# A change to a kernel

A Trainium2 kernel in Tile for eight cores. Each change is traced through the code before it is run; then its result is given, and at the end why.

## The inputs

From the reference program:

~~~python
D_MODEL = 1024
BATCH = 1
SEQ = 512
DEPTH = 1
EPS = 1e-6
POOL_WINDOWS = (2, 4, 8, 16)
POOL_GROUPS = 4
POOL_WIDTH = D_MODEL // 2
POOL_GROUP_DIM = POOL_WIDTH // POOL_GROUPS
DN_HEADS = 8
DN_HEAD_DIM = 128
DN_WIDTH = DN_HEADS * DN_HEAD_DIM
CONV_WIDTH = 4
CHUNK = 64
PEER_HEADS = 8
N_KEYS = 128
N_EXPERTS = N_KEYS * N_KEYS
PEER_TOPK = 16
PEER_HALF = 128
PEER_QUERY_DIM = 2 * PEER_HALF
PEER_BLOCK = 64
SPLIT_POINTS = (
    POOL_WIDTH,
    POOL_WIDTH + 3 * DN_WIDTH,
    POOL_WIDTH + 4 * DN_WIDTH,
    POOL_WIDTH + 4 * DN_WIDTH + DN_HEADS,
    POOL_WIDTH + 4 * DN_WIDTH + 2 * DN_HEADS,
    POOL_WIDTH + 4 * DN_WIDTH + 2 * DN_HEADS + D_MODEL,
)
IN_COLS = POOL_WIDTH + 4 * DN_WIDTH + 2 * DN_HEADS + 2 * D_MODEL
kernel_name = "hybrid_pool_deltanet_peer_block"
_drawn_inputs = setup_float32
def setup_float32(seed: int = 0) -> dict:
    key = jax.random.key(0)
    ks = jax.random.split(key, 20)
    f32 = jnp.float32
    def nrm(k, shape, scale):
        return scale * jax.random.normal(k, shape, f32)
    def gain(k, shape):
        return 1.0 + 0.05 * jax.random.normal(k, shape, f32)
    dt = jnp.exp(jax.random.uniform(ks[7], (DEPTH, DN_HEADS), f32, math.log(1e-3), math.log(1e-1)))
    dt_bias = dt + jnp.log(-jnp.expm1(-dt))
    a_log = jnp.log(jax.random.uniform(ks[8], (DEPTH, DN_HEADS), f32, 1.0, 16.0))
    return {
        "x": jax.random.normal(ks[0], (BATCH, SEQ, D_MODEL), f32),
        "mix_norm_w": gain(ks[1], (DEPTH, D_MODEL)),
        "w_in": nrm(ks[2], (DEPTH, D_MODEL, IN_COLS), D_MODEL ** -0.5),
        "pool_w": nrm(ks[3], (DEPTH, POOL_GROUPS, POOL_GROUP_DIM, POOL_GROUP_DIM), POOL_GROUP_DIM ** -0.5),
        "pool_scale": 1.0 + 0.1 * jax.random.normal(ks[4], (DEPTH, POOL_WIDTH), f32),
        "conv_w": nrm(ks[5], (DEPTH, CONV_WIDTH, 3 * DN_WIDTH), CONV_WIDTH ** -0.5),
        "a_log": a_log,
        "dt_bias": dt_bias,
        "dn_norm_w": gain(ks[6], (DEPTH, DN_HEAD_DIM)),
        "w_pool_up": nrm(ks[9], (DEPTH, POOL_WIDTH, D_MODEL), POOL_WIDTH ** -0.5),
        "w_dn_up": nrm(ks[10], (DEPTH, DN_WIDTH, D_MODEL), DN_WIDTH ** -0.5),
        "w_mix_out": nrm(ks[11], (DEPTH, D_MODEL, D_MODEL), D_MODEL ** -0.5),
        "ffn_norm_w": gain(ks[12], (DEPTH, D_MODEL)),
        "peer_w_query": nrm(ks[13], (DEPTH, D_MODEL, PEER_HEADS * PEER_QUERY_DIM), D_MODEL ** -0.5),
        "peer_keys_1": nrm(ks[14], (DEPTH, PEER_HEADS, N_KEYS, PEER_HALF), PEER_HALF ** -0.5),
        "peer_keys_2": nrm(ks[15], (DEPTH, PEER_HEADS, N_KEYS, PEER_HALF), PEER_HALF ** -0.5),
        "peer_down": nrm(ks[16], (DEPTH, N_EXPERTS, D_MODEL), D_MODEL ** -0.5),
        "peer_up": nrm(ks[17], (DEPTH, N_EXPERTS, D_MODEL), PEER_HEADS ** -0.5),
        "final_norm_w": gain(ks[18], (D_MODEL,)),
    }
def setup_float32(seed=0):
    import zlib
    import numpy as np
    out = dict(_drawn_inputs(seed))
    spreads = {}
    factors = {}
    for name, (base, spread) in spreads.items():
        noise = np.random.default_rng([zlib.crc32(name.encode()), seed]).standard_normal(out[name].shape)
        drawn = base * np.exp(spread * noise) if base else spread * noise
        out[name] = __import__('jax').numpy.asarray(drawn.astype(out[name].dtype))
    for name, factor in factors.items():
        out[name] = (out[name] * factor).astype(out[name].dtype)
    return out
def setup_inputs():
    return {k: jnp.asarray(v).astype(jnp.bfloat16) for k, v in setup_float32(0).items()}
~~~

## The kernel

This version passes the check below. Parts that the changes do not touch are left out, as marked.

~~~python
from collections import deque
import ml_dtypes
import numpy as np
import concourse.bass as bass
import concourse.tile as tile
from concourse import mybir
from concourse.kernels.custom_comms.mesh import tile_mesh_einops_device
F32 = mybir.dt.float32
BF = mybir.dt.bfloat16
U32 = mybir.dt.uint32
ALU = mybir.AluOpType
ACT = mybir.ActivationFunctionType
AX = mybir.AxisListType
ET = mybir.EngineType
NC = 8
GROUPS = [list(range(NC))]
T = 512
D = 1024
TO = T // NC
EPS = 1e-6
NEG = -3.0e38
RECTS = ((0, 1, 16), (1, 1, 8), (2, 2, 5), (4, 4, 3), (8, 8, 1))
NCAND = sum(n * m for _, n, m in RECTS)
LEVELS = (2, 4, 8, 16, 32, 64, 128)
def input_shard_spec():
    return {}
def const_tables():
    i = np.arange(128)
    def bd(b):
        return (i[:, None] // b == i[None, :] // b).astype(np.float32)
# ... lines 31 to 44 left out
    return (pt.astype(ml_dtypes.bfloat16), np.concatenate(cb, 1).astype(ml_dtypes.bfloat16),
            np.concatenate(cf, 1).astype(np.float32), sel.astype(ml_dtypes.bfloat16))
def kernel(tc: tile.TileContext, ins: dict, outs: list) -> None:
    with tc.manual_schedule(engines={ET.PE, ET.Activation, ET.DVE}):
        body(tc, ins, outs)
def body(tc, ins, outs):
# ... lines 51 to 53 left out
    V, S, G, PE = nc.vector, nc.scalar, nc.gpsimd, nc.tensor
# ... lines 55 to 62 left out
    with tc.tile_pool(name="cst", bufs=1) as cst, \
         tc.tile_pool(name="ps", bufs=5, space=bass.MemoryType.PSUM) as psp, \
         tc.tile_pool(name="ps2", bufs=3, space=bass.MemoryType.PSUM) as psq:
        def pst(shape=(128, 512), dt=F32):
            return psp.tile(list(shape), dt, name="ps", tag="ps")
        s2 = tc.tile_pool(name="s2", bufs=1, side="right")
        s2p = s2.__enter__()
        e1_cm = tc.tile_pool(name="e1", bufs=1, side="right")
        e1 = e1_cm.__enter__()
        sw = tc.tile_pool(name="sw", bufs=1, side="right")
        swp = sw.__enter__()
        ep_cm = tc.tile_pool(name="ep", bufs=1)
        ep = ep_cm.__enter__()
        ident = cst.tile([128, 128], BF, name="ident")
        ones_b = cst.tile([128, 512], BF, name="ones_b")
        ones_m = ones_b[:, 0:128]
        V.memset(ones_b[:], 1.0)
        rows = e1.tile([8, 128], BF, name="rows")
        rowc = e1.tile([12, 128], BF, name="rowc")
        rows2 = e1.tile([21, 128], BF, name="rows2")
        x_sb = e1.tile([128, 4, D], BF, name="x_sb", tag="x_sb")
        wh = {key: e1.tile([128, 8, n], BF, name="wh", tag=f"wh{key}")
              for key, n in (("K", 128), ("V", 128), ("Q", 128), ("Z", 128), ("0", 128), ("1", 128), ("P", 66))}
        adt = ep.tile([128, 2], BF, name="adt")
        S.dma_start(out=rows[:], in_=ins["mix_norm_w"][0].rearrange("(k p) -> k p", p=128))
# ... lines 88 to 90 left out
        with tc.manual_schedule(engines={ET.Pool}):
# ... lines 92 to 96 left out
            Pz = ep.tile([128, 7, 4, 64], F32, name="Pz")
        S.preload_act_table_set("natural_log_exp_and_others")
        HB = 512
        def ldw(key, c, o=0, n=128):
            nc.sync.dma_start(out=wh[key][:, :, o:o + n], in_=w_in[:, :, bass.ds(c, n)])
        ldw("P", pid * 64, 0, 64)
# ... lines 103 to 105 left out
        cf = ep.tile([128, 2, 128], F32, name="cf")
# ... lines 107 to 111 left out
        mk = ep.tile([128, 7, 128], BF, name="mk")
# ... lines 113 to 117 left out
        ptab = ep.tile([128, 3, 128], BF, name="ptab")
# ... lines 119 to 123 left out
        downT = cst.tile([128, 8, 16, 128], BF, name="downT")
        hT = cst.tile([128, 8, TO], F32, name="hT")
        x2 = cst.tile([128, 8, 8, TO], BF, name="x2")
        xn2 = cst.tile([128, 8, TO], BF, name="xn2")
        eps_t = cst.tile([128, 1], F32, name="eps_t")
        epq = cst.tile([128, 1], F32, name="epq")
        e16 = cst.tile([128, 1], F32, name="e16")
        wq = cst.tile([128, 8, 256], BF, name="wq")
        keysT = cst.tile([128, 2, 128], BF, name="keysT")
        sel = cst.tile([128, TO], BF, name="sel")
# ... lines 134 to 136 left out
        TT = [ep.tile([128, 384], BF, name=f"TT{n}") for n in range(4)]
        Tm = [t_[:, 0:128] for t_ in TT]
        Tt = [t_[:, 128:256] for t_ in TT]
        dnup = swp.tile([128, 8, D], BF, name="dnup")
        plup = swp.tile([128, 4, D], BF, name="plup")
        plw = swp.tile([64, 8, 128], BF, name="plw")
        mixw = swp.tile([128, 8, D], BF, name="mixw")
        xo = s2p.tile([TO, D], BF, name="xo")
        kst = s2p.tile([128, 2, 128], BF, name="kst")
        dn_d = ins["peer_down"][0].rearrange("(a b) d -> a b d", b=128)
        dsts = {}
        def load_dn(q4, ap):
            nc.sync.dma_start(out=ap, in_=dn_d[:, bass.ds(pid * 16 + q4, 1), :].rearrange("a b d -> a (b d)"))
            dsts[q4] = ap
        def load_early():
            nc.sync.dma_start(out=dnup[:], in_=ins["w_dn_up"][0].rearrange("(k p) n -> p k n", p=128))
            nc.sync.dma_start(out=mixw[:], in_=ins["w_mix_out"][0].rearrange("(k p) n -> p k n", p=128))
            xa = e1.tile([128, 4, D], BF, name="xa", tag="x_sb")
            for q4 in range(4):
                load_dn(q4, xa[:, q4, :])
            nc.sync.dma_start(out=wq[:], in_=ins["peer_w_query"][0].rearrange("(k p) n -> p k n", p=128)[:, :, bass.ds(pid * 256, 256)])
        def load_wh(keys):
            for key in keys:
                t_ = e1.tile([128, 8, 128], BF, name="xw", tag=f"wh{key}")
                V.memset(t_[0:1, 0, 0:2], 0.0)
                load_dn(4 + "KQVZ01".index(key), t_[:].rearrange("p k c -> p (k c)"))
# ... lines 163 to 169 left out
        nxt_unit = [0]
        def bg(n, engs="VA", pool="q", lag=1):
            for u in range(n):
                if nxt_unit[0] >= 32:
                    break
                q4, hh = divmod(nxt_unit[0], 2)
                dst = dsts[q4]
                if pool == "q":
                    p = psq.tile([128, 4, 128], BF, name="psd", tag="psd")
                else:
                    p = pst([128, 4, 128], BF)
                for k in range(4):
                    kk = 4 * hh + k
                    PE.transpose(p[:, k, :], dst[:, kk * 128:(kk + 1) * 128], ident[:])
                def evac(e, p=p, q4=q4, hh=hh):
                    (V.tensor_copy if e == "V" else S.copy)(downT[:, 4 * hh:4 * hh + 4, q4, :], p[:])
                pend.append((evac, engs[nxt_unit[0] % len(engs)]))
                nxt_unit[0] += 1
                while len(pend) > lag:
                    f, e = pend.popleft()
                    f(e)
        def bg_flush():
            while pend:
                f, e = pend.popleft()
                f(e)
        def warm(n, pool="q"):
            for _ in range(n):
                p = pst() if pool == "p" else psq.tile([128, 512], F32, name="psd", tag="psd")
                PE.matmul(p[:], ones_m, ones_b[:], start=True, stop=True)
        vecs = e1.tile([128, 8], F32, name="vecs")
        vecc = e1.tile([128, 12], F32, name="vecc")
        vec2 = cst.tile([128, 21], F32, name="vec2")
        ss1 = e1.tile([128, 4], F32, name="ss1")
        rs1 = e1.tile([128, 4], F32, name="rs1")
        mh = ep.tile([128, 4], F32, name="mh")
        V.memset(mh[:], -0.5)
        xT = ep.tile([128, 8, T], BF, name="xT")
        pre = ep.tile([128, 3, T + 4], BF, name="pre")
        V.memset(pre[:, :, 0:4], 0.0)
        bin1 = ep.tile([128, 8, 3, TO], BF, name="bin1")
        bout1 = s2p.tile([128, 8, 3, TO], BF, name="bout1")
        V.memset(bin1[64:128, :, 2, :], 0.0)
        def ssq(i, a):
            junk = ep.tile([128, D], BF, name="junk", tag="scr", bufs=2)
            if a:
                act(junk[:], x_sb[:, i, :], ACT.Square, accum_out=ss1[:, i:i + 1])
            else:
                V.scalar_tensor_tensor(junk[:], x_sb[:, i, :], 1.0, x_sb[:, i, :], ALU.mult, ALU.mult,
                                       accum_out=ss1[:, i:i + 1])
        xb = {}
        def xtr(i):
            half, i2 = divmod(i, 2)
            for kk in range(2):
                if i2 == 0:
                    xb[half, kk] = pst([128, 4, 256], BF)
                for k in range(4):
                    PE.transpose(xb[half, kk][:, k, i2 * 128:(i2 + 1) * 128],
                                 x_sb[:, i, (4 * kk + k) * 128:(4 * kk + k + 1) * 128], ident[:])
        def xevac(half, engs="VAVAVAVA", o=0):
            for e, kx in zip(engs, (0, 4, 1, 5, 2, 6, 3, 7)[o:]):
                dst = xT[:, kx, half * 256:(half + 1) * 256]
                src = xb[half, kx // 4][:, kx % 4, :]
                if e == "V":
                    V.tensor_scalar(dst, src, vecs[:, kx:kx + 1], None, ALU.mult)
                else:
                    act(dst, src, ACT.Copy, scale=vecs[:, kx:kx + 1])
        def rows_t(src, n, dst):
            p = psq.tile([128, n], BF, name="psd", tag="psd")
            PE.transpose(p[:], src[:], ident[:n, :n])
            V.tensor_copy(dst[:], p[:])
        def rs_of(i, n=1):
            act(rs1[:, i:i + n], ss1[:, i:i + n], ACT.Ln, scale=1.0 / D, bias=eps_t[:])
            act(rs1[:, i:i + n], rs1[:, i:i + n], ACT.Exp, scale=-0.5)
        def scale_x(i, eng):
            eng.tensor_scalar(x_sb[:, i, :], x_sb[:, i, :], rs1[:, i:i + 1], 0.0, ALU.mult, ALU.add)
# ... lines 245 to 267 left out
        diag = ep.tile([128, 12, 128], BF, name="diag")
        def build_diag(j, eng):
            eng.tensor_tensor(diag[:, 4 * j:4 * j + 4, :], ident[:].unsqueeze(1).to_broadcast([128, 4, 128]),
                              vecc[:, 4 * j:4 * j + 4].unsqueeze(2).to_broadcast([128, 4, 128]), ALU.mult)
        load_early()
        bag = {}
        pba = pst([128, 4, 66])
        def pba_mm(n):
            for k in range(8):
                PE.matmul(pba[:, n, :], xT[:, k, n * 128:(n + 1) * 128], wh["P"][:, k, :], start=k == 0, stop=k == 7)
        def proj_items(key, wkey, pool=None):
            def one(k):
                if k == 0:
                    bag[key] = pst([128, T]) if pool else psq.tile([128, T], F32, name="psd", tag="psd")
                PE.matmul(bag[key][:], wh[wkey][:, k, :], xT[:, k, :], start=k == 0, stop=k == 7)
            return [lambda k=k: one(k) for k in range(8)]
        def conv_items(key, j, pool=None):
            def one(t):
                if t == 0:
                    bag[key] = pst([128, T]) if pool else psq.tile([128, T], F32, name="psd", tag="psd")
                PE.matmul(bag[key][:], diag[:, 4 * j + t, :], pre[:, j, 1 + t:1 + t + T], start=t == 0, stop=t == 3)
            return [lambda t=t: one(t) for t in range(4)]
        def run(fs):
            for f in fs:
                f()
        warm(2)
        pba_mm(0)
        pba_mm(1)
        warm(2)
        rows_t(rowc, 12, vecc)
        build_diag(1, G)
# ... lines 299 to 302 left out
        adf = ep.tile([128, 2], F32, name="adf")
        plT = ep.tile([128, 4, 64], BF, name="plT")
        beta = ep.tile([128, 4], F32, name="beta")
        al = ep.tile([128, 4], F32, name="al")
        ab = ep.tile([128, 4], F32, name="ab")
        gg = ep.tile([128, 4], F32, name="gg")
        ea = ep.tile([128, 1], F32, name="ea")
        V.tensor_copy(adf[:], adt[:])
        V.tensor_scalar(al[:], pba[:, :, 65], adf[:, 1:2], None, ALU.add)
        V.scalar_tensor_tensor(ab[:], al[:], -1.0, al[:], ALU.mult, ALU.min)
        run(proj_items("k", "K", 1))
# ... lines 314 to 317 left out
        S.preload_act_table_set("exp_and_others")
        def evac_pre(j, p):
            V.tensor_copy(pre[:, j, 4:], p[:])
        def f2(name):
            return ep.tile([128, T], F32, name=name, tag="f2", bufs=4)
        def tanh_half(p):
            th = f2("th")
            act(th[:], p[:], ACT.Tanh, scale=0.5)
            return th
        QT = ep.tile([128, T], BF, name="QT")
        KT = ep.tile([128, T], BF, name="KT")
        VT = ep.tile([128, T], BF, name="VT")
# ... lines 330 to 332 left out
        V.tensor_copy(gbc[:].rearrange("p (n c) -> p n c", n=4), gg[:].unsqueeze(2).to_broadcast([128, 4, 128]))
        evac_pre(1, bag["k"])
        V.tensor_copy(plT[:], pba[:, :, 0:64])
        V.tensor_scalar(beta[:], beta[:], 1.0, None, ALU.add)
        V.reciprocal(beta[:], beta[:])
        pgc = psq.tile([128, 4], F32, name="psd", tag="psd")
        PE.matmul(pgc[:], triu_f, gg[:], start=True, stop=True)
        pgb = pst()
        for n in range(4):
            PE.matmul(pgb[:, n * 128:(n + 1) * 128], gbc[:, n * 128:(n + 1) * 128], triu_f, start=True, stop=True)
        run(conv_items("ck", 1, 1))
        pck = bag["ck"]
        qi = proj_items("q", "Q")
        run(qi[0:6])
        vi = proj_items("v", "V")
        ngc = ep.tile([128, 4], F32, name="ngc")
        V.tensor_scalar(ngc[:], pgc[:], -1.0, None, ALU.mult)
        Eu = f2("Eu")
        Eb = ep.tile([128, T], BF, name="Eb")
# ... lines 352 to 357 left out
        egc = ep.tile([128, T], BF, name="egc")
        glast = ep.tile([128, 4], F32, name="glast")
        sqk = ep.tile([128, T], BF, name="sqk", tag="sq", bufs=2)
        act(sqk[:], KT[:], ACT.Square)
        pkk = pst()
        for n in range(4):
            c = slice(n * 128, (n + 1) * 128)
            PE.matmul(pkk[:, c], KT[:, c], KT[:, c], start=True, stop=True)
        run(qi[6:8])
        run(vi[0:4])
        pks = pst([128, 4])
        for n in range(4):
            PE.matmul(pks[:, n:n + 1], sqk[:, n * 128:(n + 1) * 128], ones_b[:, 0:1], start=True, stop=True)
        def m4(a):
            return a.unsqueeze(1).to_broadcast([128, 4, 128])
        def v4(a):
            return a.rearrange("p (n c) -> p n c", c=128)
        Lt = ep.tile([128, T], BF, name="Lt")
        Lof = ep.tile([128, 7, T], BF, name="Lof")
        V.tensor_tensor(Lt[:], pkk[:], Eb[:], ALU.mult)
        ksum = ep.tile([128, 4], F32, name="ksum")
        r2k = ep.tile([128, 4], F32, name="r2k")
        nb2 = ep.tile([128, 4], F32, name="nb2")
        rk = ep.tile([128, 4], F32, name="rk")
        vsc = ep.tile([128, 4], F32, name="vsc")
        def lof(eng, li):
            eng.tensor_tensor(v4(Lof[:, li, :]), v4(Lt[:]), m4(mk[:, li, :]), ALU.mult)
        lof(V, 0)
        for li in range(2, 7):
            lof(G, li)
        act(egc[:], pgb[:], ACT.Exp)
        V.tensor_scalar(ksum[:], pks[:], 4.0 * EPS, None, ALU.add)
        V.reciprocal(r2k[:], ksum[:])
        V.scalar_tensor_tensor(nb2[:], r2k[:], -1.0, beta[:], ALU.mult, ALU.mult)
        run(vi[4:8])
        V.tensor_copy(glast[:], pgb[:].rearrange("p (n c) -> p n c", c=128)[:, :, 127])
        G.tensor_tensor(rk[:], ksum[:], mh[:], ALU.pow)
        work = deque()
        def pe_item(f):
            work.append((True, f))
        def x_item(f):
            work.append((False, f))
        def fill(n):
            while work and (n > 0 or not work[0][0]):
                is_pe, f = work.popleft()
                f()
                n -= is_pe
        Pb = Pz[:].rearrange("p a b c -> p (a b c)").bitcast(BF).rearrange("p (a b c) -> p a b c", a=7, b=4)
        bank = {}
        def half(a, par, w):
            return a.rearrange("p (g two w) -> p g two w", two=2, w=w)[:, :, par, :]
        def both(n, w):
            a = TT[n][:, 0:2 * (128 + w)].rearrange("p (a c) -> p a c", a=2)[:, :, 0:128]
            return a.rearrange("p a (g two w) -> p a g two w", two=2, w=w)[:, :, :, 0, :]
        def first(li, pair):
            w, last = LEVELS[li] // 2, li == len(LEVELS) - 1
            for n in pair:
                bank[n] = pst([128, 256])
                PE.matmul(bank[n][:, 0:64], Lof[:, li, n * 128:(n + 1) * 128], half(Tm[n], 0, w), start=True, stop=True)
            for n in pair:
                dst = half(Pb[:, li, n, :], 0, w)
                src = bank[n][:, 0:64].rearrange("p (g w) -> p g w", w=w)
                if n < 2:
                    V.tensor_scalar(dst, src, nb2[:, n:n + 1], None, ALU.mult)
                else:
                    act(dst, src, ACT.Copy, scale=nb2[:, n:n + 1])
        def second(li, pair):
            w, last = LEVELS[li] // 2, li == len(LEVELS) - 1
            for n in pair:
                Pn = Pb[:, li, n, :]
                o = [bank[n][:, 128 + 64 * x:192 + 64 * x] for x in range(2)]
                for x in range(1 if last else 0, 2):
                    if n >= 2:
                        PE.matmul(o[x], ident[:], half((Tm, Tt)[x][n], x, w), start=True, stop=False)
                    if x == 0:
                        PE.matmul(o[0], Tt[n], half(Pn, 0, w), start=n < 2, stop=True)
                    else:
                        PE.matmul(o[1], Pn, half(Tt[n], 1, w), start=n < 2, stop=True)
            for n in pair:
                if last:
                    dst = half(Tt[n], 1, w)
                    src = bank[n][:, 192:256].rearrange("p (g w) -> p g w", w=w)
                else:
                    dst = both(n, w)
                    src = bank[n][:, 128:256].rearrange("p (a g w) -> p a g w", a=2, w=w)
                if n < 2:
                    V.tensor_tensor(dst, src, dst, ALU.add)
                else:
                    act(dst, src, ACT.Copy)
        QD = ep.tile([128, T], BF, name="QD")
        At = ep.tile([128, T], BF, name="At")
        Kd = ep.tile([128, T], BF, name="Kd")
        Kb = ep.tile([128, T], BF, name="Kb")
        Vb = ep.tile([128, T], BF, name="Vb")
        kd = ep.tile([128, 4], F32, name="kd")
        be = ep.tile([128, 4], F32, name="be")
        egl = ep.tile([128, 4], F32, name="egl")
        sqq = ep.tile([128, T], BF, name="sqq", tag="sq", bufs=2)
        zz = ep.tile([128, T], BF, name="zz")
        og = ep.tile([128, T], BF, name="og")
        xoT = s2p.tile([128, 8, TO], BF, name="xoT")
        def f_small():
            act(be[:], ngc[:], ACT.Exp, scale=-1.0)
            act(egl[:], glast[:], ACT.Exp)
            V.tensor_tensor(be[:], be[:], nb2[:], ALU.mult)
            V.tensor_tensor(kd[:], glast[:], ngc[:], ALU.add)
            act(kd[:], kd[:], ACT.Exp)
        def psq_tr(key, src, dt=BF):
            bag[key] = p = psq.tile([128, T], dt, name="psd", tag="psd")
            for n in range(4):
                c = slice(n * 128, (n + 1) * 128)
                PE.transpose(p[:, c], src[:, c], ident[:])
        def f_q3():
            V.scalar_tensor_tensor(QT[:], bag["thq"][:], 1.0, bag["q2"][:], ALU.add, ALU.mult)
            G.tensor_tensor(QD[:], QT[:], egc[:], ALU.mult)
            G.tensor_scalar(sqq[:], QT[:], 128.0 * 128.0 * EPS, 0.0, ALU.mult, ALU.add)
            G.tensor_tensor(sqq[:], sqq[:], QT[:], ALU.mult)
        def f_v3():
            V.scalar_tensor_tensor(VT[:], bag["thv"][:], 1.0, bag["cv"][:], ALU.add, ALU.mult)
            V.scalar_tensor_tensor(vsc[:], rk[:], 0.5, beta[:], ALU.mult, ALU.mult)
        def f_vt2(n):
            c = slice(n * 128, (n + 1) * 128)
            act(Vb[:, c], bag["vt"][:, c], ACT.Copy, scale=vsc[:, n:n + 1])
        def f_kt2(n):
            c = slice(n * 128, (n + 1) * 128)
            if n:
                act(Kb[:, c], bag["kt"][:, c], ACT.Copy, scale=be[:, n:n + 1])
            if n < 3:
                act(Kd[:, c], bag["kt"][:, c], ACT.Copy, scale=kd[:, n:n + 1])
        def f_at():
            bag["at"] = p = psq.tile([128, T], F32, name="psd", tag="psd")
            for n in range(4):
                c = slice(n * 128, (n + 1) * 128)
                PE.matmul(p[:, c], KT[:, c], QT[:, c], start=True, stop=True)
        def f_at2():
            V.tensor_tensor(At[:], bag["at"][:], Eb[:], ALU.mult)
        def f_vecs():
            p = psq.tile([128, 21], BF, name="psd", tag="psd")
            PE.transpose(p[:], rows2[:], ident[:21, :21])
            V.tensor_copy(vec2[:], p[:])
            V.tensor_scalar(vec2[:, DNW:DNW + 1], vec2[:, DNW:DNW + 1], 0.5, None, ALU.mult)
        def f_gate(j):
            act(bin1[:, :, j, :], bag[f"g{j}"][:].rearrange("p (s t) -> p s t", s=8), ACT.Tanh, scale=0.5)
        def f_pool():
            bag["pool"] = p = psq.tile([64, T], F32, name="psd", tag="psd")
            for n in range(4):
                c = slice(n * 128, (n + 1) * 128)
                PE.matmul(p[:, c], plT[:, n, :], ptab[:, min(n, 1), :], start=True, stop=n == 0)
                if n:
                    PE.matmul(p[:, c], plT[:, n - 1, :], ptab[:, 2, :], start=False, stop=True)
        def f_zz():
            V.scalar_tensor_tensor(zz[:], bag["thz"][:], 1.0, bag["z"][:], ALU.add, ALU.mult)
        def f_xo():
            pxo = psq.tile([128, 8, TO], BF, name="psd", tag="psd")
            for k in range(8):
                PE.transpose(pxo[:, k, :], xo[:, k * 128:(k + 1) * 128], ident[:TO, :TO])
            V.tensor_copy(xoT[:], pxo[:])
        def f_keys():
            pkt = psq.tile([128, 2, 128], BF, name="psd", tag="psd")
            for half_ in range(2):
                PE.transpose(pkt[:, half_, :], kst[:, half_, :], ident[:])
            S.copy(keysT[:], pkt[:])
        def seq(pes, xs):
            xs = dict(xs)
            for i, f in enumerate(pes):
                pe_item(f)
                if i in xs:
                    x_item(xs[i])
        def later(f, *a):
            return lambda: f(*a)
        pe_item(lambda: psq_tr("kt", KT))
        x_item(f_small)
        seq(conv_items("q2", 0), {})
        x_item(lambda: bag.update(thq=tanh_half(bag["q2"])))
        x_item(lambda: evac_pre(2, bag["v"]))
        seq(proj_items("z", "Z"), {0: later(f_kt2, 0), 1: f_q3, 2: later(f_kt2, 1), 4: later(f_kt2, 2), 6: later(f_kt2, 3)})
        seq(conv_items("cv", 2), {0: lambda: bag.update(thz=tanh_half(bag["z"])), 2: f_zz})
        pe_item(f_at)
        x_item(lambda: bag.update(thv=tanh_half(bag["cv"])))
        pe_item(f_pool)
        x_item(f_v3)
        pe_item(f_vecs)
        x_item(f_at2)
        g0, g1 = proj_items("g0", "0"), proj_items("g1", "1")
        seq(g0[0:4], {0: lambda: S.copy(bin1[0:64, :, 2, :], bag["pool"][:].rearrange("p (s t) -> p s t", s=8))})
        pe_item(lambda: psq_tr("vt", VT))
        seq(g0[4:8], {n: later(f_vt2, n) for n in range(4)})
        seq(g1, {0: later(f_gate, 0)})
        x_item(later(f_gate, 1))
        pe_item(f_xo)
        pe_item(f_keys)
        PA, PB = (0, 2), (1, 3)
        for li in range(len(LEVELS)):
            first(li, PA)
            if li:
                second(li - 1, PB)
            if li < 1:
                lof(V, li + 1)
                S.copy(pre[:, 0, 4:], bag["q"][:])
            fill(2)
            second(li, PA)
            first(li, PB)
            fill(2)
        second(len(LEVELS) - 1, PB)
        Wt = [None] * 4
        for n in range(1, 4):
            c = slice(n * 128, (n + 1) * 128)
            pw = pst([128, 128])
            PE.matmul(pw[:], Kb[:, c], Tt[n], start=True, stop=True)
            t_ = ep.tile([128, 128], BF, name="Wt", tag=f"Wt{n}")
            act(t_[:], pw[:], ACT.Copy)
            Wt[n] = t_
        St = ep.tile([128, 128], F32, name="St")
        Sb = None
        oS = ep.tile([128, T], F32, name="oS")
        osq = ep.tile([128, T], BF, name="osq", tag="sq2", bufs=1)
        rob = ep.tile([128, T], BF, name="rob", tag="sq3", bufs=1)
        def pv_start(n):
            p = pst([128, 128])
            PE.matmul(p[:], Tt[n], Vb[:, n * 128:(n + 1) * 128], start=True, stop=n == 0)
            return p
        def left():
            return len([1 for w_ in work if w_[0]])
        def onorm(c, part):
            if part == 0:
                bag["pn"] = pn = psq.tile([128, T], F32, name="psd", tag="psd")
                PE.matmul(pn[:, c], ones_m, sqq[:, c], start=True, stop=False)
                PE.matmul(pn[:, c], ones_m, osq[:, c], start=False, stop=True)
                return
            ro = f2("ro")
            act(ro[:, c], bag["pn"][:, c], ACT.Ln, scale=1.0 / 128, bias=epq[:])
            act(rob[:, c], ro[:, c], ACT.Exp, scale=-0.5)
            V.tensor_tensor(og[:, c], oS[:, c], rob[:, c], ALU.mult)
        def left():
            return len([1 for w_ in work if w_[0]])
# ... lines 593 to 596 left out
        for n in range(4):
            c = slice(n * 128, (n + 1) * 128)
            po = pst([128, 128])
            if n:
                PE.matmul(pvn[:], Wt[n][:], Sb[:], start=False, stop=True)
                PE.matmul(po[:], Sb[:], QD[:, c], start=True, stop=False)
            vn = ep.tile([128, 128], BF, name="vn", tag="vn", bufs=2)
# ... lines 604 to 611 left out
            if n < 3:
                pkv = pst([128, 128])
                PE.matmul(pkv[:], Kd[:, c], vn[:], start=True, stop=True)
            PE.matmul(po[:], vn[:], At[:, c], start=n == 0, stop=True)
            if n < 3:
                Sn = ep.tile([128, 128], BF, name="Sb", tag="Sb2", bufs=2)
                if n == 0:
                    V.tensor_copy(Sn[:], pkv[:])
                    S.copy(St[:], pkv[:])
                else:
                    V.scalar_tensor_tensor(Sn[:], St[:], egl[:, n:n + 1], pkv[:], ALU.mult, ALU.add)
                    V.scalar_tensor_tensor(St[:], St[:], egl[:, n:n + 1], pkv[:], ALU.mult, ALU.add)
# ... lines 624 to 627 left out
                if n == 2:
                    bg(2, "AV", "q")
                if n == 1:
                    S.preload_act_table_set("natural_log_exp_and_others")
                    tile_mesh_einops_device(tc, bout1[:].rearrange("p s j t -> p s (j t)"),
                                            bin1[:].rearrange("p s j t -> p (s j t)"),
                                            rearrange="R p (S c) -> S p R c", replica_groups=GROUPS)
        act(osq[:, 384:], po[:], ACT.Square)
        V.scalar_tensor_tensor(oS[:, 384:], po[:], vec2[:, DNW:DNW + 1], zz[:, 384:], ALU.mult, ALU.mult)
        onorm(slice(0, 384), 1)
        onorm(slice(384, 512), 0)
        warm(3, "p")
        ypT = s2p.tile([128, 4, TO], BF, name="ypT")
        pyp = pst([128, 4, TO])
        for g in range(4):
            for h in range(2):
                PE.matmul(pyp[:, g, :], plw[:, 2 * g + h, :], bout1[0:64, 2 * g + h, 2, :], start=h == 0, stop=h == 1)
        V.tensor_tensor(ypT[:], pyp[:], vec2[:, PSC:PSC + 4].unsqueeze(2).to_broadcast([128, 4, TO]), ALU.mult)
        onorm(slice(384, 512), 1)
        load_wh("01")
        pya = pst([128, 8, TO])
        for m in range(8):
            for g in range(4):
                PE.matmul(pya[:, m, :], plup[:, g, m * 128:(m + 1) * 128], ypT[:, g, :], start=g == 0, stop=g == 3)
        ya = s2p.tile([128, 8, TO], F32, name="ya", tag="sf", bufs=2)
        V.scalar_tensor_tensor(ya[:], bout1[:, :, 0, :], 1.0, pya[:], ALU.add, ALU.mult)
        oT = s2p.tile([128, 8, TO], BF, name="oT")
        tile_mesh_einops_device(tc, oT[:], og[:], rearrange="R p (S c) -> S p R c", replica_groups=GROUPS)
        ep_cm.__exit__(None, None, None)
        late_cm = tc.tile_pool(name="late", bufs=1, reuse_waits="tile")
        lp = late_cm.__enter__()
        aT = lp.tile([128, 16, 4, 8, TO // 4], BF, name="aT")
        grs = [lp.tile([128, 8, 16, TO // 4], BF, name=f"gr{i}") for i in range(4)]
        def h4(a, h):
            return a[:, 4 * h:4 * h + 4]
        for q4 in range(10, 16):
            ap = grs[(q4 - 10) // 2][:].rearrange("p r j t -> p (r j t)")[:, (q4 % 2) * D:(q4 % 2) * D + D]
            V.memset(ap[0:1, 0:2], 0.0)
            load_dn(q4, ap)
        yb = s2p.tile([128, 8, TO], F32, name="yb", tag="sf", bufs=2)
        mg = s2p.tile([128, 8, TO], BF, name="mg")
        for h in range(2):
            pyb = pst([128, 4, TO])
            for m in range(4 * h, 4 * h + 4):
                for k in range(8):
# ... lines 673 to 675 left out
        hsq = s2p.tile([128, 8, TO], BF, name="hsq")
        hw = s2p.tile([128, 8, TO], F32, name="hw", tag="sf", bufs=2)
        phs = [pst([128, 4, TO]) for _ in range(2)]
        for kh in range(2):
            for m in range(8):
                for k in range(4 * kh, 4 * kh + 4):
                    PE.matmul(phs[m // 4][:, m % 4, :], mixw[:, k, m * 128:(m + 1) * 128], mg[:, k, :],
                              start=k == 0 and m % 4 == 0, stop=k == 7 and m % 4 == 3)
        for h in range(2):
            ph = phs[h]
            V.scalar_tensor_tensor(h4(hT, h), ph[:], 0.5, h4(xoT, h), ALU.mult, ALU.add)
            act(h4(hsq, h), h4(hT, h), ACT.Square)
        for h in range(2):
            V.tensor_tensor(h4(hw, h), h4(hT, h), vec2[:, W2 + 4 * h:W2 + 4 * h + 4].unsqueeze(2).to_broadcast([128, 4, TO]), ALU.mult)
        pss = pst([128, TO])
        for k in range(8):
            PE.matmul(pss[:], ones_m, hsq[:, k, :], start=k == 0, stop=k == 7)
        r2 = s2p.tile([128, TO], F32, name="r2")
        act(r2[:], pss[:], ACT.Ln, scale=1.0 / D, bias=eps_t[:])
        act(r2[:], r2[:], ACT.Exp, scale=-0.5)
        V.tensor_tensor(xn2[:], hw[:], r2[:].unsqueeze(1).to_broadcast([128, 8, TO]), ALU.mult)
        tile_mesh_einops_device(tc, x2[:].rearrange("p r k t -> p r (k t)"), xn2[:].rearrange("p k t -> p (k t)"),
                                repeat="R p c -> S p R c", replica_groups=GROUPS)
        S.preload_act_table_set("gelu_and_others")
        bg(10, "AV", "p", 3)
        warm(5)
        sw.__exit__(None, None, None)
        ub_cm = tc.tile_pool(name="ub", bufs=1, side="right", reuse_waits="tile")
        ub = ub_cm.__enter__()
        upw = ub.tile([128, 16, D], BF, name="upw")
        rt_cm = tc.tile_pool(name="rt", bufs=1, reuse_waits="tile")
        lt = rt_cm.__enter__()
        up_d = ins["peer_up"][0].rearrange("(a b) d -> a b d", b=128)
        iok = lt.tile([128, 128], U32, name="iok")
        G.iota(iok[:], pattern=[[1, 128]], base=0, channel_multiplier=0)
        iorep = lt.tile([128, 128, 16], BF, name="iorep")
        G.iota(iorep[:], pattern=[[1, 128], [0, 16]], base=0, channel_multiplier=0, allow_small_or_imprecise_dtypes=True)
        qT = lt.tile([128, 2, T], BF, name="qT")
        for half in range(2):
            p = pst([128, 8, TO])
            for k in range(8):
                PE.matmul(p[:], wq[:, k, half * 128:half * 128 + 128], x2[:, :, k, :], start=k == 0, stop=k == 7)
            src = p[:].rearrange("p r t -> p (r t)")
            if half:
                V.tensor_copy(qT[:, half, :], src)
            else:
                S.copy(qT[:, half, :], src)
        psc = [pst([128, 4, 128]), pst([128, 4, 128])]
        for half in range(2):
            for n in range(4):
# ... lines 726 to 729 left out
        s_emb = lt.tile([128, 2, 4, 128], U32, name="s_emb")
# ... lines 731 to 733 left out
        NP = 4
        PT = TO // NP
        dj = [0]
        def down(n=1):
            for _ in range(n):
                j = dj[0]
                if j >= 16:
                    return
                dj[0] += 1
                p = pst([128, 8, TO])
                for k in range(8):
                    PE.matmul(p[:], downT[:, k, j, :], x2[:, :, k, :], start=k == 0, stop=k == 7)
                    if k % 4 == 3 and nxt_unit[0] < 32:
                        bg(1, "A", "q", 1)
                if nxt_unit[0] >= 32:
                    bg_flush()
                act(aT[:, j].rearrange("p n r t -> p r n t"), p[:].rearrange("p r (n t) -> p r n t", n=NP), ACT.Gelu)
        v16 = lt.tile([128, 2, 4, 16], F32, name="v16")
        tmp = lt.tile([128, 2, 4, 128], F32, name="tmp")
# ... lines 753 to 760 left out
        ib = lt.tile([128, 2, 4, 16], U32, name="ib")
        vm = lt.tile([128, 2, 4, 16], F32, name="vm")
# ... lines 763 to 768 left out
        cand = lt.tile([128, 4, NCAND], F32, name="cand")
        cidx = lt.tile([128, 4, NCAND], U32, name="cidx")
        off = 0
        for k0, n, m in RECTS:
            def rect(a):
                return a[:, :, off:off + n * m].rearrange("p h (a b) -> p h a b", b=m)
            def fst(a):
                return a[:, 0, :, k0:k0 + n].unsqueeze(3).to_broadcast([128, 4, n, m])
            def snd(a):
                return a[:, 1, :, 0:m].unsqueeze(2).to_broadcast([128, 4, n, m])
# ... lines 779 to 783 left out
        w16 = lt.tile([128, 4, 16], F32, name="w16")
# ... lines 785 to 791 left out
        scu = lt.tile([128, 4, 16], U32, name="scu")
        V.tensor_scalar(scu[:], wu, 0xFFFFC000, 0, ALU.bitwise_and, ALU.bitwise_or)
        ii = lt.tile([128, 2, 4, 16], U32, name="ii")
        V.tensor_scalar(ii[:, 0], wu, 7, 127, ALU.logical_shift_right, ALU.bitwise_and)
        V.tensor_scalar(ii[:, 1], wu, 127, 0, ALU.bitwise_and, ALU.bitwise_or)
        r3 = lt.tile([128, 3, 4, 16], BF, name="r3")
        V.tensor_copy(r3[:, 0:2], ii[:])
        ex = lt.tile([128, 4, 16], F32, name="ex")
        zs = lt.tile([128, 4], F32, name="zs")
        down(4)
        act(ex[:], scu[:].bitcast(F32), ACT.Exp, bias=e16[:])
        S.preload_act_table_set("gelu_and_others")
# ... lines 804 to 806 left out
        r3d = lt.tile([128, 8, 3, 16], BF, name="r3d")
        for b in range(2):
            V.tensor_copy(r3d[:, b::2], r3[:].rearrange("p a n k -> p n a k"))
        land = lt.tile([128, 8, 3, 16], BF, name="land")
        tile_mesh_einops_device(tc, land[:].rearrange("p r a k -> p r (a k)"), r3d[:].rearrange("p s a k -> p (s a k)"),
                                rearrange="R p (S c) -> S p R c", replica_groups=GROUPS)
        down(2)
        landc = lt.tile([128, 3, 8, 16], BF, name="landc")
        V.tensor_copy(landc[:].rearrange("p a r k -> p r a k"), land[:])
        p3 = pst([128, 3, TO])
        for a in range(3):
            PE.matmul(p3[:, a, :], landc[:, a].rearrange("p r k -> p (r k)"), sel[:], start=True, stop=True)
        rT = lt.tile([128, 3, TO], BF, name="rT")
        V.tensor_copy(rT[:], p3[:])
        gr = []
        def mulA(pc, js):
            for j in js:
                V.tensor_tensor(aT[:, j, pc], aT[:, j, pc], gr[pc][:, :, j, :], ALU.mult)
        hots = {}
        def onehots(pc):
            ts = slice(pc * PT, (pc + 1) * PT)
            o1 = lt.tile([128, 128, PT], BF, name="o1", tag="o1", bufs=2)
            o2 = lt.tile([128, 128, PT], BF, name="o2", tag="o2", bufs=2)
            def bc(a):
                return rT[:, a, ts].unsqueeze(1).to_broadcast([128, 128, PT])
            V.tensor_tensor(o1[:], iorep[:], bc(0), ALU.is_equal)
            V.tensor_tensor(o2[:], iorep[:], bc(1), ALU.is_equal)
            V.tensor_tensor(o2[:], o2[:], bc(2), ALU.mult)
            hots[pc] = (o1, o2)
        def gate_piece(pc):
            o1, o2 = hots[pc]
            gs = lt.tile([128, 128, PT], BF, name="gs", tag="gs", bufs=2)
            for t0 in range(0, PT, 4):
                p = psq.tile([128, 4, 128], F32, name="psd", tag="psd")
                for t in range(4):
                    PE.matmul(p[:, t, :], o1[:, :, t0 + t], o2[:, :, t0 + t], start=True, stop=True)
                S.copy(gs[:, :, t0:t0 + 4].rearrange("p i t -> p t i"), p[:])
            tile_mesh_einops_device(tc, grs[pc][:].rearrange("p r j t -> p r (j t)"),
                                    gs[:].rearrange("p i t -> p (i t)"),
                                    rearrange="R p (S c) -> S p R c", replica_groups=GROUPS)
            gr.append(grs[pc])
        onehots(0)
        onehots(1)
        down(2)
        gate_piece(0)
        onehots(2)
        down(1)
        gate_piece(1)
        onehots(3)
        down(2)
        gate_piece(2)
        down(2)
        gate_piece(3)
        n0 = dj[0]
        mulA(0, range(n0))
        mulA(1, range(n0))
        down(16)
        mulA(2, range(n0))
        for j in range(n0, 16):
            for pc in range(3):
                mulA(pc, [j])
        S.preload_act_table_set("natural_log_exp_and_others")
        rt_cm.__exit__(None, None, None)
        l2_cm = tc.tile_pool(name="l2", bufs=1, reuse_waits="tile")
        l2 = l2_cm.__enter__()
        hf = l2.tile([128, 8, TO], F32, name="hf")
        hfw = l2.tile([128, 8, TO], F32, name="hfw")
        class Part:
            pass
        def part_new(p0, p1, tag, gs):
            q = Part()
            q.p0, q.p1, q.n, q.tp = p0, p1, p1 - p0, (p1 - p0) * PT
            q.t = slice(p0 * PT, p1 * PT)
            q.gs = gs
            q.ys = [l2.tile([128, 8, gs, q.tp], BF, name=f"ys{tag}{g}") for g in range(8 // gs)]
            q.yr = [l2.tile([128, 8, gs, q.tp], BF, name=f"yr{tag}{g}") for g in range(8 // gs)]
            q.tag = tag
            return q
        def up(q, m):
            p = pst([128, q.n, 8, PT])
            for j in range(16):
                PE.matmul(p[:], upw[:, j, m * 128:(m + 1) * 128], aT[:, j, q.p0:q.p1], start=j == 0, stop=j == 15)
            src = p[:].rearrange("p n r t -> p r n t")
            dst = q.ys[m // q.gs][:, :, m % q.gs, :].rearrange("p r (n t) -> p r n t", n=q.n)
            if m % 2:
                V.tensor_copy(dst, src)
            else:
                S.copy(dst, src)
        def send(q, g):
            tile_mesh_einops_device(tc, q.yr[g][:].rearrange("p r m t -> p r (m t)"),
                                    q.ys[g][:].rearrange("p s m t -> p (s m t)"),
                                    rearrange="R p (S c) -> S p R c", replica_groups=GROUPS)
        def reduce(q, g):
            gs = q.gs
            p = pst([128, gs, q.tp])
            for r in range(8):
                PE.matmul(p[:], ident[:], q.yr[g][:, r], start=r == 0, stop=r == 7)
            ms = slice(gs * g, gs * g + gs)
            V.tensor_tensor(hf[:, ms, q.t], p[:], hT[:, ms, q.t], ALU.add)
            if g == 0:
                q.fsq = l2.tile([128, 8, q.tp], BF, name=f"fsq{q.tag}")
            act(q.fsq[:, ms], hf[:, ms, q.t], ACT.Square)
            V.tensor_tensor(hfw[:, ms, q.t], hf[:, ms, q.t],
                            vec2[:, WF + gs * g:WF + gs * g + gs].unsqueeze(2).to_broadcast([128, gs, q.tp]), ALU.mult)
        def norm(q):
            pf = pst([128, q.tp])
            for k in range(8):
                PE.matmul(pf[:], ones_m, q.fsq[:, k, :], start=k == 0, stop=k == 7)
            rf = l2.tile([128, q.tp], F32, name=f"rf{q.tag}")
            act(rf[:], pf[:], ACT.Ln, scale=1.0 / D, bias=eps_t[:])
            act(rf[:], rf[:], ACT.Exp, scale=-0.5)
            q.of = l2.tile([128, 8, q.tp], BF, name=f"of{q.tag}")
            V.tensor_tensor(q.of[:], hfw[:, :, q.t], rf[:].unsqueeze(1).to_broadcast([128, 8, q.tp]), ALU.mult)
        def finish_part(q):
            pof = [pst([q.tp, 4, 128], BF) for _ in range(2)]
            for k in range(8):
                PE.transpose(pof[k // 4][:, k % 4, :], q.of[:, k, :], ident[:])
            oo = l2.tile([q.tp, D], BF, name=f"oo{q.tag}")
            V.tensor_copy(oo[:, 0:512], pof[0][:].rearrange("p k d -> p (k d)"))
            S.copy(oo[:, 512:], pof[1][:].rearrange("p k d -> p (k d)"))
            q.oall = oall = l2.tile([q.tp, 8, D], BF, name=f"oall{q.tag}")
            tile_mesh_einops_device(tc, oall[:], oo[:], repeat="R p c -> S p R c", replica_groups=GROUPS)
        def store(q, eng):
            eng.dma_start(out=out.rearrange("(r p) d -> p r d", p=TO)[q.t], in_=q.oall[:])
        A = part_new(0, 3, "a", 4)
        B = part_new(3, 4, "b", 8)
# ... lines 933 to 949 left out
        send(B, 0)
        warm(10)
        reduce(B, 0)
        store(A, S)
        warm(2)
        norm(B)
        warm(3)
# ... lines 957 to 964 left out
~~~

## The check

Each version is built for the chip and then run in the instruction-level simulator with its race detector on. The run must end, and the outputs must be finite and agree with the reference within bounds. A version can fail by a data race, a semaphore race, a deadlock, NaN or inf, wrong values, a read of memory that it has not written, or a refusal by the build. The simulator fills memory that was never written with NaN and refuses most reads of bytes that still belong to an earlier tile. Tile gives a tile its slot at its first write; tiles of one tag take their slots in the order in which the code first writes them, while other ready work may be reordered; a deadlock over slots is found when the kernel is built. The race detector takes semaphore waits and drains, with what follows from them, as order. Queue order serves between TensorE's matmuls and transposes, except in the row-tile case below; on another engine it does not order a compute instruction's write after an earlier compute instruction's read, whatever the distance. It also counts as data races, when nothing orders them, two engines on one PSUM bank and 32-partition quadrant, reads included; two matmuls from different row tiles of one tiling mode into one bank and quadrant; and two Pool instructions in which different Q7 cores both read or both write the same 16 partitions, the cores being counted from each operand's start partition. A wait on an engine's compute instruction covers its earlier compute instructions. Most reads of SBUF or PSUM bytes last written under another tensor's name are refused, padding included.

## Change 1, to the kernel above

~~~diff
--- before.py
+++ after.py
@@ -386,6 +386,7 @@
         for li in range(2, 7):
             lof(G, li)
         act(egc[:], pgb[:], ACT.Exp)
+        S.copy(pre[:, 0, 4:], bag["q"][:])
         V.tensor_scalar(ksum[:], pks[:], 4.0 * EPS, None, ALU.add)
         V.reciprocal(r2k[:], ksum[:])
         V.scalar_tensor_tensor(nb2[:], r2k[:], -1.0, beta[:], ALU.mult, ALU.mult)
@@ -462,8 +463,8 @@
             V.tensor_tensor(be[:], be[:], nb2[:], ALU.mult)
             V.tensor_tensor(kd[:], glast[:], ngc[:], ALU.add)
             act(kd[:], kd[:], ACT.Exp)
-        def psq_tr(key, src, dt=BF):
-            bag[key] = p = psq.tile([128, T], dt, name="psd", tag="psd")
+        def psq_tr(key, src, p=None):
+            bag[key] = p = p or psq.tile([128, T], BF, name="psd", tag="psd")
             for n in range(4):
                 c = slice(n * 128, (n + 1) * 128)
                 PE.transpose(p[:, c], src[:, c], ident[:])
@@ -485,7 +486,7 @@
             if n < 3:
                 act(Kd[:, c], bag["kt"][:, c], ACT.Copy, scale=kd[:, n:n + 1])
         def f_at():
-            bag["at"] = p = psq.tile([128, T], F32, name="psd", tag="psd")
+            bag["at"] = p = pst()
             for n in range(4):
                 c = slice(n * 128, (n + 1) * 128)
                 PE.matmul(p[:, c], KT[:, c], QT[:, c], start=True, stop=True)
@@ -499,7 +500,7 @@
         def f_gate(j):
             act(bin1[:, :, j, :], bag[f"g{j}"][:].rearrange("p (s t) -> p s t", s=8), ACT.Tanh, scale=0.5)
         def f_pool():
-            bag["pool"] = p = psq.tile([64, T], F32, name="psd", tag="psd")
+            bag["pool"] = p = pst([64, T])
             for n in range(4):
                 c = slice(n * 128, (n + 1) * 128)
                 PE.matmul(p[:, c], plT[:, n, :], ptab[:, min(n, 1), :], start=True, stop=n == 0)
@@ -529,19 +530,18 @@
         x_item(f_small)
         seq(conv_items("q2", 0), {})
         x_item(lambda: bag.update(thq=tanh_half(bag["q2"])))
-        x_item(lambda: evac_pre(2, bag["v"]))
         seq(proj_items("z", "Z"), {0: later(f_kt2, 0), 1: f_q3, 2: later(f_kt2, 1), 4: later(f_kt2, 2), 6: later(f_kt2, 3)})
         seq(conv_items("cv", 2), {0: lambda: bag.update(thz=tanh_half(bag["z"])), 2: f_zz})
         pe_item(f_at)
         x_item(lambda: bag.update(thv=tanh_half(bag["cv"])))
         pe_item(f_pool)
-        x_item(f_v3)
-        pe_item(f_vecs)
         x_item(f_at2)
         g0, g1 = proj_items("g0", "0"), proj_items("g1", "1")
-        seq(g0[0:4], {0: lambda: S.copy(bin1[0:64, :, 2, :], bag["pool"][:].rearrange("p (s t) -> p s t", s=8))})
-        pe_item(lambda: psq_tr("vt", VT))
-        seq(g0[4:8], {n: later(f_vt2, n) for n in range(4)})
+        x_item(f_v3)
+        seq(g0[0:2], {0: lambda: S.copy(bin1[0:64, :, 2, :], bag["pool"][:].rearrange("p (s t) -> p s t", s=8))})
+        pe_item(lambda: psq_tr("vt", VT, pst((128, T), BF)))
+        seq(g0[2:8], {n: later(f_vt2, n) for n in range(4)})
+        pe_item(f_vecs)
         seq(g1, {0: later(f_gate, 0)})
         x_item(later(f_gate, 1))
         pe_item(f_xo)
@@ -553,7 +553,7 @@
                 second(li - 1, PB)
             if li < 1:
                 lof(V, li + 1)
-                S.copy(pre[:, 0, 4:], bag["q"][:])
+                evac_pre(2, bag["v"])
             fill(2)
             second(li, PA)
             first(li, PB)
@@ -613,6 +613,8 @@
                 pkv = pst([128, 128])
                 PE.matmul(pkv[:], Kd[:, c], vn[:], start=True, stop=True)
             PE.matmul(po[:], vn[:], At[:, c], start=n == 0, stop=True)
+            if n == 3:
+                bg(3, "A", "p", 9)
             if n < 3:
                 Sn = ep.tile([128, 128], BF, name="Sb", tag="Sb2", bufs=2)
                 if n == 0:
@@ -636,7 +638,6 @@
         V.scalar_tensor_tensor(oS[:, 384:], po[:], vec2[:, DNW:DNW + 1], zz[:, 384:], ALU.mult, ALU.mult)
         onorm(slice(0, 384), 1)
         onorm(slice(384, 512), 0)
-        warm(3, "p")
         ypT = s2p.tile([128, 4, TO], BF, name="ypT")
         pyp = pst([128, 4, TO])
         for g in range(4):
@@ -687,6 +688,7 @@
             act(h4(hsq, h), h4(hT, h), ACT.Square)
         for h in range(2):
             V.tensor_tensor(h4(hw, h), h4(hT, h), vec2[:, W2 + 4 * h:W2 + 4 * h + 4].unsqueeze(2).to_broadcast([128, 4, TO]), ALU.mult)
+        bg(2, "VA", "p", 9)
         pss = pst([128, TO])
         for k in range(8):
             PE.matmul(pss[:], ones_m, hsq[:, k, :], start=k == 0, stop=k == 7)
@@ -697,8 +699,7 @@
         tile_mesh_einops_device(tc, x2[:].rearrange("p r k t -> p r (k t)"), xn2[:].rearrange("p k t -> p (k t)"),
                                 repeat="R p c -> S p R c", replica_groups=GROUPS)
         S.preload_act_table_set("gelu_and_others")
-        bg(10, "AV", "p", 3)
-        warm(5)
+        bg(18, "VAV", "p", 3)
         sw.__exit__(None, None, None)
         ub_cm = tc.tile_pool(name="ub", bufs=1, side="right", reuse_waits="tile")
         ub = ub_cm.__enter__()
@@ -734,6 +735,7 @@
         NP = 4
         PT = TO // NP
         dj = [0]
+        gq = deque()
         def down(n=1):
             for _ in range(n):
                 j = dj[0]
@@ -743,10 +745,13 @@
                 p = pst([128, 8, TO])
                 for k in range(8):
                     PE.matmul(p[:], downT[:, k, j, :], x2[:, :, k, :], start=k == 0, stop=k == 7)
-                    if k % 4 == 3 and nxt_unit[0] < 32:
-                        bg(1, "A", "q", 1)
-                if nxt_unit[0] >= 32:
-                    bg_flush()
+                    if k % 4 == 3:
+                        if gq:
+                            gq.popleft()()
+                        elif nxt_unit[0] < 32:
+                            bg(1, "A", "q", 1)
+                        else:
+                            bg_flush()
                 act(aT[:, j].rearrange("p n r t -> p r n t"), p[:].rearrange("p r (n t) -> p r n t", n=NP), ACT.Gelu)
         v16 = lt.tile([128, 2, 4, 16], F32, name="v16")
         tmp = lt.tile([128, 2, 4, 128], F32, name="tmp")
@@ -836,27 +841,31 @@
         def gate_piece(pc):
             o1, o2 = hots[pc]
             gs = lt.tile([128, 128, PT], BF, name="gs", tag="gs", bufs=2)
-            for t0 in range(0, PT, 4):
+            def group(t0):
                 p = psq.tile([128, 4, 128], F32, name="psd", tag="psd")
                 for t in range(4):
                     PE.matmul(p[:, t, :], o1[:, :, t0 + t], o2[:, :, t0 + t], start=True, stop=True)
                 S.copy(gs[:, :, t0:t0 + 4].rearrange("p i t -> p t i"), p[:])
-            tile_mesh_einops_device(tc, grs[pc][:].rearrange("p r j t -> p r (j t)"),
-                                    gs[:].rearrange("p i t -> p (i t)"),
-                                    rearrange="R p (S c) -> S p R c", replica_groups=GROUPS)
+                if t0 + 4 == PT:
+                    tile_mesh_einops_device(tc, grs[pc][:].rearrange("p r j t -> p r (j t)"),
+                                            gs[:].rearrange("p i t -> p (i t)"),
+                                            rearrange="R p (S c) -> S p R c", replica_groups=GROUPS)
             gr.append(grs[pc])
+            gq.extend((lambda t0=t0: group(t0)) for t0 in range(0, PT, 4))
         onehots(0)
         onehots(1)
         down(2)
         gate_piece(0)
         onehots(2)
-        down(1)
+        down(2)
         gate_piece(1)
         onehots(3)
         down(2)
         gate_piece(2)
         down(2)
         gate_piece(3)
+        down(2)
+        bg_flush()
         n0 = dj[0]
         mulA(0, range(n0))
         mulA(1, range(n0))
~~~

### Trace

1. The diff, hunk by hunk.
 - The `q` evacuation `S.copy(pre[:, 0, 4:], bag["q"][:])` moves ahead of the levels; `v`'s takes its place at `li` 0 on VectorE.
 - `psq_tr` takes an optional tile. `f_at`, `f_pool` and the `vt` transpose move from tag "psd" (3 banks) to tag "ps" (5 banks).
 - The work list is reordered: `f_vecs` later, `f_v3` after `f_at2`, `vt` after two `g0` items.
 - `bg(3, "A", "p", 9)` is added at `n == 3`, `bg(2, "VA", "p", 9)` before `pss`. `warm(3, "p")` goes. `bg(10...)` and `warm(5)` become `bg(18, "VAV", "p", 3)`.
 - `down` pops gate groups from `gq`. `gate_piece` queues them. One more `down`, then `down(2)` and `bg_flush()`.

2. Is `q` complete when ScalarE copies it early? `run(qi[0:6])` and `run(qi[6:8])` both stand before `act(egc[:], pgb[:], ACT.Exp)`, and the copy follows that line. The `k == 7` matmul with `stop` precedes it. `v` ends with `run(vi[4:8])`, before the levels. `conv_items("q2", 0)` reads `pre[:, 0]` in the first fills, later still. Closed by the `run(qi[6:8])` line.

3. Work order. TensorE items: 1 `kt`, 2-5 `q2`, 6-13 `z`, 14-17 `cv`, 18 `f_at`, 19 `f_pool`, 20-21 `g0`, 22 `vt`, 23-28 `g0`, 29 `f_vecs`, 30-37 `g1`, 38 `f_xo`, 39 `f_keys`. Two fills of 2 per level take four items: level 0 takes 1-4, level 4 takes 17-20, level 5 takes 21-24, level 6 takes 25-28. The count stays 39. `f_v3` (after 19) writes VT before item 22, and `vsc` before `f_vt2`. `f_vecs` now falls after the levels; its consumers `oS` for n below 3, and the fills there, are partly in left-out lines, so of the `oS` uses only the printed one on `oS[:, 384:]` can be followed, and nothing is concluded from the rest.

4. Do tag "ps" banks suffice in the levels? The order of TensorE, ScalarE and VectorE is the code's, since `tc.manual_schedule(engines={ET.PE, ET.Activation, ET.DVE})` wraps the body. So a slot wait is safe when some holder's last accessor stands earlier in the code.
 - Level 4: banks 0 and 2, then `at`: 3. `first(4, PB)` with 0 and 2 finished: `at`, 1, 3. `f_pool`: 4. Then `f_at2` and the pool copy release two.
 - Level 5: 1, 3, 0, 2: 4. After `second(4, PB)`, `vt` makes 3. After `first(5, PB)`: `vt`, 1, 3.
 - Level 6: `first(6, PA)` adds 0 and 2: exactly 5. `second(5, PB)` frees 1 and 3, and `f_vt2` 2 and 3 run in the fill.
 The maximum equals `bufs=5`, so it fits.

5. Tag "psd" loses users: `kt`, `q2` and `z` are 3 live at most. `z` and `cv` follow, then `g0`, `vecs`, `g1`. `kt` ends at `f_kt2` 3, after `z` item 6. That tag closes as well.

6. The late evacuations. In `bg`, each unit takes a tile, transposes four blocks, and appends its copy to `pend`; the copy is emitted only by `while len(pend) > lag`. At `n == 2`, `bg(2, "AV", "q")` with lag 1 leaves one "psd" unit pending. At `n == 3`, `bg(3, "A", "p", 9)` adds three "ps" units: `pend` is 4, and 4 > 9 is false, so no copy is emitted. Live "ps" tiles: `po` and three units, 4. `left-out` lines 604-611 could change the pending count before this, but pending "psd" tiles cannot exceed that tag's three banks, one of which `pn` needs; so up to two more units there do not reach 10.

7. From there to `pss`, holders of tag "ps": `po` ends with `osq` and `oS[:, 384:]`. `pyp` is the fourth live tile and ends at `ypT`. `pya` likewise, ended by `ya`. `pyb` for h = 0 and 1 brings at most 5; its evacuation lies in left-out lines 673-675. `phs` takes two: 3 + 2 = 5. The two `V.scalar_tensor_tensor(h4(hT, h), ph[:], ...)` end `phs`. Is any copy from `pend` emitted in the printed stretch? `load_wh`, `load_dn`, `onorm` and the exchanges do not touch `pend`; no `bg_flush()` appears.

8. Then `bg(2, "VA", "p", 9)`: two more units, on the two banks that `phs` left. `pend` is 1 + 3 + 2 = 6, and 6 > 9 is false. All five "ps" banks now hold transposes with their only reader not yet emitted. The next line is `pss = pst([128, TO])`, and `PE.matmul(pss[:], ones_m, hsq[:, k, :], ...)` is its first write, which needs a sixth bank.

9. Can a holder finish by another route? The first copies come from `bg(18, "VAV", "p", 3)`. Its first unit is itself a later "ps" tile. On ScalarE the copies stand behind `act(r2[:], pss[:], ACT.Ln, ...)`, which reads `pss`. On VectorE a copy stands behind `V.tensor_tensor(xn2[:], hw[:], r2[:]...)`, which needs `r2`. The Trainium skill's PSUM page gives 8 banks per partition, and 5 + 3 are all assigned, so no spare bank exists. The `pss` matmul waits for a copy, the copy waits behind a reader of `pss`. That is a cycle on every schedule, since the three queues keep the code's order.

10. Could the units be exhausted, so that `bg` breaks early? `nxt_unit` stops at 32, while `bg(18)` and the calls in `down` still expect units; the printed earlier call takes 2. The five units exist.

11. Remaining places. `gq`: PT is 16, so 4 groups per piece, 16 in all; eight `down` steps after `gate_piece(0)` (2+2+2+2) pop two each, 16. `dj` reaches 4 + 2 + 2 + 8 = 16, so `n0` is 16. `onehots(2)` reuses tag "o1" before the groups of piece 0 are coded, yet those matmuls need only ScalarE evacuations, so VectorE merely waits. No cycle there.

12. Weighing: the levels fit at exactly five banks, and the gate queue's counts agree. The `pss` allocation after five deferred units has no releasable bank, and it fails before anything runs: a slot deadlock, found when the kernel is built. The only residual doubt is a flush in lines left out. The forecast is a deadlock.

Verdict before the run: it deadlocks (chance of passing: 5 in 100).

### Result

The version deadlocked.

~~~text
concourse.bass_interp.DeadlockException: Deadlock detected!
Tile ps_1168 (needed by I-1169, InstMatmult from kernel.py::694) is waiting for a slot of tag 'ps' (without tag= or offset=, a tile's tag is its name) of pool 'ps' (bufs=5); all of that tag's slots are held by ps_1158, ps_1163, ps_904, ps_909, ps_914.
If the tiles on a line above must be live at the same time, raise bufs= for their tag or give some of them another tag.
Core 0, ins I-1170, InstMatmult from kernel.py::694 deadlocked waiting for instruction I-1169, InstMatmult from kernel.py::694 to start in instruction I-1170
Core 0, ins I-1171, InstMatmult from kernel.py::694 deadlocked waiting for instruction I-1170, InstMatmult from kernel.py::694 to start in instruction I-1171
Core 0, ins I-1178, InstActivation from kernel.py::696 deadlocked waiting for instruction I-1176, InstMatmult from kernel.py::694 to complete in instruction I-1178
Core 0, ins I-1179, InstActivation from kernel.py::697 deadlocked waiting for instruction I-1178, InstActivation from kernel.py::696 to complete in instruction I-1179
Core 0, ins I-1180, InstTensorTensor from kernel.py::698 deadlocked waiting for instruction I-1179, InstActivatio
~~~

## Trying a fix

Steps 8 and 9 found it: ps_1168 is `pss`; ps_904, ps_909 and ps_914 are the three units of `n == 3`, ps_1158 and ps_1163 those of `bg(2, "VA", "p", 9)`. Its lag of 9 is the fault; copies must be emitted there, before `pss`.

~~~diff
--- before.py
+++ after.py
@@ -689,5 +689,5 @@
         for h in range(2):
             V.tensor_tensor(h4(hw, h), h4(hT, h), vec2[:, W2 + 4 * h:W2 + 4 * h + 4].unsqueeze(2).to_broadcast([128, 4, TO]), ALU.mult)
-        bg(2, "VA", "p", 9)
+        bg(2, "VA", "p", 3)
         pss = pst([128, TO])
         for k in range(8):
~~~

With lag 3 the pending list ends at three units, so `pss` is the fourth tile of tag "ps" and the first unit of `bg(18, "VAV", "p", 3)` the fifth. The emitted copies wait on nothing later. Three pending units plus the two `psc` tiles also make five. A second fault may still hide: `f_vecs` now comes after the levels and its first readers are likely in lines left out, as are possible further `down` calls. A pass is likelier than not. Chance of passing: 80 in 100.

The patched version passed the check.

The pass confirms that emitting older copies before `pss` ends the wait; the patched version was not run on a chip. It cures the fault and keeps the early transposes, giving up the longer deferral at that call. "copies must be emitted there" is too narrow: an earlier flush after `n == 3` would do. The `f_vecs` and `down` doubts were guesses at left-out lines. The lag of 9 at `n == 3` can stay.

## Why change 1 failed

Tag "ps" has `bufs=5`, and a unit of `bg` gives its slot back only through its evacuation copy, which `while len(pend) > lag` emits. The manual schedule keeps TensorE, ScalarE and VectorE in code order, so a copy coded behind a reader of `pss`, or behind an instruction that waits for that reader, cannot free the slot that `pss` needs. The deciding rule is the code's slot count.

Before the change no printed call deferred a "ps" unit ahead of `pss`: the first came in `bg(10, "AV", "p", 3)`, after `xn2`.

On a chip. The build stops while the instructions are being ordered, so no program exists and nothing reaches a chip.

The trace in hindsight. Steps 8 and 9 decided it, and the message confirms the holders and the waiting matmul.

Step 11's sum holds for the printed calls: `down(4)`, `down(2)` and `down(2)` before `gate_piece(0)`, then four `down(2)`, which give 16.

Step 6's bound on units pending from lines 604-611 and step 7's `pyb` evacuation in lines 673-675 rested on left-out lines. The holder list settles that no copy of the five held units was emitted before `pss`, and that `pyb` no longer held a slot. The exact length of `pend` is not shown.

Step 3 left open whether `f_vecs`, moved behind the levels, still precedes its first readers. The patched version passed, so no check objected to that order.

To carry over. When a change defers PSUM evacuations through a larger lag, count the tiles still held at each later allocation of the same tag, and find where in code order the copy that frees one is emitted.
